# A change to a kernel

A Trainium2 kernel in Tile. Each change is traced through the code before it is run; then its result is given, and at the end why.

## The inputs

From the reference program:

~~~python
D_MODEL = 1024
BATCH = 1
SEQ = 512
DEPTH = 1
DEC_BATCH = 1
DEC_SEQ = 1024
PAST_LEN = 128
HEAD_DIM = 128
A_Q_HEADS = 8
A_KV_HEADS = 2
A_HALF_WINDOW = 128
A_BLOCK = 128
B_GROUPS = ((128, 1), (512, 4), (2048, 16))
B_HEADS = 4
B_BLOCK = 64
D_FF = 4 * D_MODEL
ROPE_THETA = 10000.0
EPS = 1e-6
NEG = -1e30
A_Q = A_Q_HEADS * HEAD_DIM
A_KV = A_KV_HEADS * HEAD_DIM
B_W = B_HEADS * HEAD_DIM
N_B = len(B_GROUPS)
D_IN = A_Q + 2 * A_KV + 3 * N_B * B_W + 2 * D_MODEL
kernel_name = "hybrid_window_dilated_encoder"
_drawn_inputs = setup_inputs
def setup_inputs(seed: int = 0) -> dict:
    key = jax.random.key(seed)
    ks = jax.random.split(key, 14)
    f32 = jnp.float32
    def nrm(k, shape, scale):
        return jax.random.normal(k, shape, f32) * scale
    return {
        "x_prompt": nrm(ks[0], (BATCH, SEQ, D_MODEL), 1.0),
        "x_sample": nrm(ks[1], (DEC_BATCH, DEC_SEQ, D_MODEL), 1.0),
        "w_in": nrm(ks[2], (DEPTH, D_MODEL, D_IN), D_MODEL ** -0.5),
        "sink": nrm(ks[3], (DEPTH, A_Q_HEADS), 0.5),
        "w_a": nrm(ks[4], (DEPTH, A_Q, D_MODEL), A_Q ** -0.5),
        "w_b": nrm(ks[5], (DEPTH, B_W, D_MODEL), B_W ** -0.5),
        "w_o": nrm(ks[6], (DEPTH, D_MODEL, D_MODEL), D_MODEL ** -0.5),
        "g_pre_mix": 1.0 + nrm(ks[7], (DEPTH, D_MODEL), 0.1),
        "g_post_mix": 1.0 + nrm(ks[8], (DEPTH, D_MODEL), 0.1),
        "g_pre_mlp": 1.0 + nrm(ks[9], (DEPTH, D_MODEL), 0.1),
        "g_post_mlp": 1.0 + nrm(ks[10], (DEPTH, D_MODEL), 0.1),
        "w_1": nrm(ks[11], (DEPTH, D_MODEL, D_FF), D_MODEL ** -0.5),
        "w_2": nrm(ks[12], (DEPTH, D_FF, D_MODEL), D_FF ** -0.5),
    }
def setup_inputs(seed=0):
    import zlib
    import numpy as np
    out = dict(_drawn_inputs(seed))
    spreads = {}
    factors = {'sink': 8.0}
    for name, (base, spread) in spreads.items():
        noise = np.random.default_rng([zlib.crc32(name.encode()), seed]).standard_normal(out[name].shape)
        drawn = base * np.exp(spread * noise) if base else spread * noise
        out[name] = __import__('jax').numpy.asarray(drawn.astype(out[name].dtype))
    for name, factor in factors.items():
        out[name] = (out[name] * factor).astype(out[name].dtype)
    return out
~~~

## The kernel

This version passes the check below. Parts that the changes do not touch are left out, as marked.

~~~python
from contextlib import ExitStack
import numpy as np
import concourse.bass as bass
import concourse.tile as tile
from concourse import mybir
from concourse._compat import with_exitstack
F32 = mybir.dt.float32
F32R = mybir.dt.float32r
BF16 = mybir.dt.bfloat16
AF = mybir.ActivationFunctionType
ALU = mybir.AluOpType
PSUM = bass.MemoryType.PSUM
DRAM = bass.MemoryType.DRAM
D = 1024
HD = 128
P = 128
KT = D // P
DFF = 4096
# ... lines 19 to 22 left out
SEQS = (512, 1024)
BIG = 3.0e38
T = sum(SEQS)
OFF = (0, SEQS[0])
NT = T // 512
NR = T // P
def _table():
    half, L = HD // 2, max(SEQS)
    inv = np.power(np.float64(10000.0), -np.arange(half, dtype=np.float64) / half).astype(np.float32)
    ang = (np.arange(L, dtype=np.float32)[None, :] * inv[:, None]).astype(np.float32).astype(np.float64)
# ... lines 33 to 42 left out
    out += [band(p, p, 64), same(4)]
    return np.concatenate(out, 1).astype(np.float32)
M_A, M_1, M_2L, M_3L, M_2S, M_3S, M_END = np.cumsum([0, 384, 256, 384, 128, 128, 128]).tolist()
@with_exitstack
def encoder_kernel(ctx: ExitStack, tc: tile.TileContext, A: dict, outs: dict):
    nc = tc.nc
    w_in, w_a, w_b, w_o, w_1, w_2 = (A[k][0] for k in ("w_in", "w_a", "w_b", "w_o", "w_1", "w_2"))
    xs = [A[k][0].rearrange("(r p) d -> r p d", p=P) for k in ("x_prompt", "x_sample")]
    ys = [outs[k][0].rearrange("(r p) d -> r p d", p=P) for k in ("y_prompt", "y_sample")]
# ... lines 52 to 63 stand in the diff
    nc.sync.dma_start(ident, A["ident"])
    mhalf = fixed.tile([P, 1], F32, name="mhalf")
    nc.vector.memset(mhalf, -0.5)
    nsink = fixed.tile([P, AQ], F32, name="nsink")
    ones = fixed.tile([1, P], F32, name="ones")
    nc.vector.memset(ones, 1.0)
    def bcast(pool, src, n, name, **kw):
        t = pool.tile([P, n], F32, name=name, **kw)
        nc.sync.dma_start(t, bass.AP(tensor=src.tensor, offset=src.offset, ap=[[0, P], [1, n]]))
        return t
    def load_w(src, kt, cols):
        raw = wp.tile([P, kt, cols], F32, tag="raw", name="raw", bufs=2)
        wh = wp.tile([P, kt, cols], F32R, tag="wH", name="wH")
        wl = wp.tile([P, kt, cols], F32R, tag="wL", name="wL")
        nc.sync.dma_start(raw, src.rearrange("(k p) f -> p k f", p=P))
        nc.scalar.activation(wh, raw, AF.Copy)
        nc.gpsimd.tensor_sub(wl, raw, wh.bitcast(F32))
        return wh, wl
    def split(h, l, src):
        nc.scalar.activation(h, src, AF.Copy)
        nc.vector.tensor_sub(l, src, h.bitcast(F32))
    def mm3(out, sh, sl, mh, ml, first, last):
        nc.tensor.matmul(out, sh, mh, start=first, stop=False)
        nc.tensor.matmul(out, sh, ml, start=False, stop=False)
        nc.tensor.matmul(out, sl, mh, start=False, stop=last)
    def mm_tile():
        return ps.tile([P, 512], F32, tag="mm", name="mm")
    def rstd(st):
        nc.vector.tensor_scalar(st[:, 0:1], st[:, 0:1], 1.0 / D, EPS, op0=ALU.mult, op1=ALU.add)
        nc.gpsimd.tensor_tensor(st[:, 2:3], st[:, 0:1], mhalf, op=ALU.pow)
        return st[:, 2:3]
    def rms(pool, src, junk):
        st = pool.tile([P, 3], F32, tag="rs", name="rs", bufs=4)
        nc.scalar.activation(junk, src, AF.Square, accum_out=st[:, 0:1])
        return rstd(st)
    def to_T(pools, xn, hH, hL, cols):
        pts = [p.tile([P, 4, P], F32, tag=tag, name="pt", bufs=4 if tag == "py" else None) for p, tag in pools]
        for b, pt in enumerate(pts):
            for k in range(4):
                nc.tensor.transpose(pt[:, k, :], xn[:, (4 * b + k) * P:(4 * b + k + 1) * P], ident)
        for b, pt in enumerate(pts):
            split(hH[:, 4 * b:4 * b + 4, cols], hL[:, 4 * b:4 * b + 4, cols], pt)
    hpool = tc.alloc_tile_pool(name="hT", bufs=1, reuse_waits="tile")
    hH = hpool.tile([P, KT, T], F32R, name="hH")
    hL = hpool.tile([P, KT, T], F32R, name="hL")
    psb = tc.alloc_tile_pool(name="psb", bufs=2, space=PSUM, reuse_waits="tile")
    aw = tc.alloc_tile_pool(name="aw", bufs=2, side="right", reuse_waits="tile")
    ST = [aw.tile([P, BH, 2, 3, L // P], F32, name=f"ST{i}", bufs=1) for i, L in enumerate(SEQS)]
    ST1 = [aw.tile([P, BH, 2, L // P], F32, name=f"ST1{i}", bufs=1) for i, L in enumerate(SEQS)]
    tab = aw.tile([P, 2, max(SEQS)], F32, name="tab", bufs=1)
    mask = aw.tile([P, M_END], F32, name="mask", bufs=1)
    def qk_tile(which, si, dt):
        return aw.tile([P, 2, SEQS[si]], dt, tag=f"{which}{si}", name=f"{which}{si}", bufs=1)
    held = {}
    def qk_held(which, si, dt):
        if (which, si, dt) not in held:
            held[which, si, dt] = qk_tile(which, si, dt)
        return held[which, si, dt]
    loads, units, last_use, due = [], [], [], []
    def add_load(src, kt, cols):
        loads.append((src, kt, cols))
        last_use.append(None)
        return len(loads) - 1
    def add_unit(ls, fn):
        for n in ls:
            last_use[n] = len(units)
        units.append(fn)
    raws, ws = {}, {}
    def start_load(n):
        src, kt, cols = loads[n]
        raws[n] = wp.tile([P, kt, cols], F32, tag="raw", name="raw", bufs=2)
        nc.sync.dma_start(raws[n], src.rearrange("(k p) f -> p k f", p=P))
    def end_load(n):
        src, kt, cols = loads[n]
        raw = raws.pop(n)
        wh = wp.tile([P, kt, cols], F32R, tag="wH", name="wH")
        wl = wp.tile([P, kt, cols], F32R, tag="wL", name="wL")
        for kk in (slice(0, 2), slice(2, 4)) if n < 2 else (slice(0, kt),):
            nc.scalar.activation(wh[:, kk], raw[:, kk], AF.Copy)
            (nc.vector if n == 1 and kk.start else nc.gpsimd).tensor_sub(wl[:, kk], raw[:, kk], wh[:, kk].bitcast(F32))
        ws[n] = wh, wl
    later = []
    def z_units(n, t, done):
        tk = slice(t * 512, (t + 1) * 512)
        st = {}
        def unit(k):
            if k == 0:
                st["p"] = mm_tile()
            wh, wl = ws[n]
# ... lines 153 to 157 left out
    def rope_units(n, t, which, plane, folded, out):
        si = int(t * 512 >= OFF[1])
        L = SEQS[si]
        R, b = L // P, (t * 512 - OFF[si]) // 512
        tk = slice(b * 512, (b + 1) * 512)
        def done(p):
            whole = qk_held(which, si, F32R if plane is None else F32)
            o = out[si] = whole if plane is None else whole[:, plane]
            zs = aw.tile([P, 512], F32, tag="zs", name="zs")
            zc = aw.tile([P, 512], F32, tag="zc", name="zc", bufs=1)
            ov, cv, sv = zc if plane is None else o[:, tk], zc, zs
            if folded:
                ov = o.rearrange("k (r p) -> k p r", p=P)[:, b * 512 // R:(b + 1) * 512 // R]
                cv, sv = (v.rearrange("k (p r) -> k p r", r=R) for v in (zc, zs))
            later.append(lambda: nc.vector.tensor_mul(zc, p, tab[:, 0, tk]))
            later.append(lambda: nc.vector.tensor_mul(zs[0:64], p[64:128], tab[64:128, 1, tk]))
            later.append(lambda: nc.vector.tensor_mul(zs[64:128], p[0:64], tab[0:64, 1, tk]))
            later.append(lambda: nc.vector.tensor_add(ov, cv, sv))
            if plane is None:
                later.append(lambda: nc.scalar.activation(o[:, 0, tk], zc, AF.Copy))
                later.append(lambda: nc.vector.tensor_sub(o[:, 1, tk], zc, o[:, 0, tk].bitcast(F32)))
        z_units(n, t, done)
    def gate_units(F):
        n = add_load(w_in[:, GB + F * P:GB + (F + 1) * P], KT, P)
        for t in range(NT):
            def done(p, t=t):
                gt = aw.tile([P, 512], F32, tag="zs", name="gt")
                evac(gt, p)
                nc.sync.dma_start(g_dr[F * P:(F + 1) * P, t * 512:(t + 1) * 512], gt)
# ... lines 187 to 196 left out
    def v_units(ls, kind, out, part=None):
        size = lambda s: len(range(s.start, s.stop, s.step or 1))
        todo = [[(si, j, pk)] for si in range(2) for j, pk in enumerate(picks(kind, si))]
# ... lines 200 to 207 left out
        while i < len(joined):
            grp = [joined[i]]
            one = lambda g: len(g) == 1 and size(g[0][2]) == P
# ... lines 211 to 215 left out
    def v_pair(ls, grp, out):
        st = {}
        def unit(jj, q):
# ... lines 219 to 223 left out
            for k in (2 * q, 2 * q + 1):
                wh, wl = ws[ls[k // 4]]
                mm3(st["p"][:m, jj, :], hH[:, k, pk], hL[:, k, pk], wh[:, k % 4, :], wl[:, k % 4, :],
                    k == 0, k == KT - 1)
            if jj == len(grp) - 1 and q == 3:
# ... lines 229 to 232 left out
                if len(grp) == 2:
                    si, j, _ = grp[0][0]
                    nc.scalar.copy(out[si][:, j:j + 2, :], p)
                else:
                    lo = 0
# ... lines 238 to 245 left out
    def evac(out, src):
        ev[0] += 1
        if ev[0] % 2:
            nc.scalar.copy(out, src)
        else:
            nc.vector.tensor_copy(out, src)
    def q_of(t, i):
        return t[:, i * P:(i + 1) * P]
    class Block:
        def __init__(self, hd, si, i):
            self.hd, self.si, self.i = hd, si, i
        def scores(self):
            kind, kT, qT, v, vc, head = (self.hd[x] for x in ("kind", "kT", "qT", "v", "vc", "head"))
            si, i = self.si, self.i
            L = SEQS[si]
# ... lines 261 to 268 left out
                st = aw.tile([P, 3], F32, tag="st", name="st", bufs=4)
# ... lines 270 to 309 left out
        def turn(self):
            sizes = self.sizes
            pt = psb.tile([P, len(sizes), P], F32, tag="pt", name="pt")
            self.pT = pT = aw.tile([P, len(sizes), P], F32, tag="pT", name="pT")
            a = 0
            for b, z in enumerate(sizes):
                nc.tensor.transpose(pt[:z, b, :], self.s[:, a:a + z], ident)
                a += z
            b = 0
            while b < len(sizes):
                e = b + 1
                while e < len(sizes) and sizes[e] == sizes[b]:
                    e += 1
                evac(pT[:sizes[b], b:e], pt[:sizes[b], b:e])
                b = e
# ... lines 325 to 344 left out
        for si, L in enumerate(SEQS):
            n = L // P
            tp = psb.tile([8 * n, P], F32, tag="pt", name="tp")
# ... lines 348 to 368 left out
    GB = AQ * HD + 2 * AKV * HD + 9 * 512
# ... lines 370 to 377 left out
        heads.append(dict(kind=kind, kT=kT, qT={}, v=v, vc=vc, head=head, row=o_row))
# ... lines 379 to 471 left out
    xt, xh = {}, (slice(0, 512), slice(512, D))
    def start_row(r):
        xt[r] = qk_held("kq"[r // 2 % 2], 1, F32)[:, r % 2]
        for cc in xh if r == 0 else (slice(0, D),):
            nc.sync.dma_start(xt[r][:, cc], row(xs, r)[:, cc])
    def norm_row(r):
        x = xt[r]
        junk = aw.tile([P, D], BF16, tag="zs", name="junk")
        if r:
            rs = rms(aw, x, junk)
        else:
            st = aw.tile([P, 3], F32, tag="rs", name="rs", bufs=4)
# ... lines 484 to 488 left out
            rs = rstd(st)
        for cc in (slice(0, D),) if r else xh:
# ... lines 491 to 501 left out
    for cc in xh:
# ... lines 503 to 532 left out
    slot = 0
# ... lines 534 to 557 left out
    pe.__exit__(None, None, None)
    aw.release()
    def gate(F, pool, tag, bufs):
        wh, wl = load_w(w_in[:, GB + F * P:GB + (F + 1) * P], KT, P)
        for t in range(NT):
            gt = pool.tile([P, 512], F32, tag=tag, name="gt", bufs=bufs)
            p = mm_tile()
            tk = slice(t * 512, (t + 1) * 512)
            for k in range(KT):
                mm3(p, wh[:, k], wl[:, k], hH[:, k, tk], hL[:, k, tk], k == 0, k == KT - 1)
            evac(gt, p)
            nc.sync.dma_start(g_dr[F * P:(F + 1) * P, t * 512:(t + 1) * 512], gt)
            yield
    mg = tc.alloc_tile_pool(name="mg", bufs=1, reuse_waits="tile")
    def merge(h, t):
        tk = slice(t * 512, (t + 1) * 512)
        si = int(t * 512 >= OFF[1])
        og = mg.tile([P, 3, 512], F32, tag="og", name="og")
        nc.sync.dma_start(og, o_dr.rearrange("(g p) f -> g p f", p=P)[AQ + h::BH, :, tk].rearrange("g p f -> p g f"))
        fb = mg.tile([P, 3, 512], F32, tag="fb", name="fb")
        src = f_dr[si][h, :, t * 512 - OFF[si]:(t + 1) * 512 - OFF[si]]
        nc.sync.dma_start(fb, bass.AP(tensor=src.tensor, offset=src.offset, ap=[[0, P]] + list(src.ap)))
# ... lines 580 to 582 left out
        nc.sync.dma_start(o_dr[(AQ + h) * P:(AQ + h + 1) * P, tk], og[:, 0])
    units = [(h, t) for t in range(NT) for h in range(BH)]
    for F in range(7, 16):
        for i, _ in enumerate(gate(F, mg, "gt", 2)):
            if units and (F + i) % 2:
                merge(*units.pop(0))
    mg.release()
    m1 = tc.alloc_tile_pool(name="m1", bufs=2, side="right", reuse_waits="tile")
    def load_o(j, t):
        oh = m1.tile([P, 512], F32R, tag="oH", name="oH", bufs=6)
        ol = m1.tile([P, 512], F32R, tag="oL", name="oL", bufs=6)
        raw = m1.tile([P, 512], F32, tag="ro", name="ro", bufs=3)
        nc.sync.dma_start(raw, o_dr[j * P:(j + 1) * P, t * 512:(t + 1) * 512])
        split(oh, ol, raw)
# ... lines 597 to 599 left out
    def sig(sg, b, F, t):
        nc.sync.dma_start(sg, g_dr[(b * KT + F) * P:(b * KT + F + 1) * P, t * 512:(t + 1) * 512])
        nc.scalar.activation(sg, sg, AF.Sigmoid)
        return sg
    hpool.release()
    psb.release()
    act = tc.alloc_tile_pool(name="act", bufs=3, reuse_waits="tile")
    pb = tc.alloc_tile_pool(name="pb", bufs=5, space=PSUM, reuse_waits="tile")
    def act_tile(dt=F32R):
        return (act.tile([P, KT, 512], dt, tag="aH", name="aH"), act.tile([P, KT, 512], dt, tag="aL", name="aL"))
    mT = []
    for t in range(NT):
        mH, mL = act_tile()
        mT.append((mH, mL))
        sa = [sg_tile(0) for _ in range(KT)]
        for br, (j0, j1), w in ((0, (0, AQ), w_a), (1, (AQ, AQ + BH), w_b)):
            acc = [mm_tile() if F < 3 else pb.tile([P, 512], F32, tag="m5", name="m5") for F in range(KT)]
            for j in range(j0, j1):
                wh, wl = load_w(w[(j - j0) * P:(j - j0 + 1) * P, :], 1, D)
                oh, ol = load_o(j, t)
                for F in range(KT):
                    fc = slice(F * P, (F + 1) * P)
                    mm3(acc[F], wh[:, 0, fc], wl[:, 0, fc], oh, ol, j == j0, j == j1 - 1)
            for F in range(KT):
                if br == 0:
                    sg = sig(sa[F], 0, F, t)
                    with tc.high_priority(400):
                        nc.vector.tensor_mul(sg, acc[F], sg)
                else:
                    sg = sig(sg_tile(1), 1, F, t)
                    with tc.high_priority(400):
                        nc.vector.tensor_mul(sg, acc[F], sg)
                    nc.vector.tensor_add(sa[F], sg, sa[F])
# ... lines 633 to 648 stand in the diff
            src, kt, cols = srcs[i]
            wraw[i] = wp.tile([P, kt, cols], F32, tag="raw", name="raw", bufs=2)
            nc.sync.dma_start(wraw[i], src.rearrange("(k p) f -> p k f", p=P))
    def w_split(i):
        if i < len(srcs):
            src, kt, cols = srcs[i]
            raw = wraw.pop(i)
            wh = wp.tile([P, kt, cols], F32R, tag="wH", name="wH")
            wl = wp.tile([P, kt, cols], F32R, tag="wL", name="wL")
            nc.scalar.activation(wh, raw, AF.Copy)
            nc.gpsimd.tensor_sub(wl, raw, wh.bitcast(F32))
            wsp[i] = wh, wl
    class Rows:
        def __init__(self, t):
            self.t = t
            self.sq = [yp.tile([P, 3], F32, tag="sq", name="sq", bufs=8) for _ in range(4)]
            self.yt = [yp.tile([P, D], F32, tag="yt", name="yt", bufs=4) for _ in range(4)]
            self.x, self.rs = {}, {}
        def squares(self, r, c, p, out=None):
            nc.scalar.activation(p if out is None else out, p, AF.Square, accum_out=self.sq[r][:, c:c + 1])
# ... lines 669 to 676 stand in the diff
                nc.gpsimd.tensor_add(st[:, 0:1], st[:, 0:1], st[:, 1:2])
            nc.gpsimd.tensor_scalar(st[:, 0:1], st[:, 0:1], 1.0 / D, EPS, op0=ALU.mult, op1=ALU.add)
            nc.gpsimd.tensor_tensor(st[:, 2:3], st[:, 0:1], mhalf, op=ALU.pow)
# ... lines 680 to 694 stand in the diff
            nc.scalar.activation(self.yt[r], self.x[r], AF.Square, accum_out=st[:, 0:1])
            return st
        def pre_factor(self, r, st):
            self.rs[r] = self.factor(st, False)
# ... lines 699 to 708 stand in the diff
    def py_tile(tag):
        if tag == "mm":
            return mm_tile()
        return pm.tile([P, 512], F32, tag=tag, name="py", bufs=4 if tag == "py" else 1)
    last = None
    mid = tc.manual_schedule()
    mid.__enter__()
    for i in range(3):
        w_start(i)
    w_split(0)
    w_split(1)
# ... lines 720 to 727 stand in the diff
        if last:
            for r in {0: (0, 1), 1: (2,), 2: (3,)}.get(spot, ()):
                last.first(r)
        w_split(i + 2)
        if last and spot < 4:
            last.second(spot)
        wh, wl = wsp.pop(i)
        mH, mL = mT[t]
        for r in (1, 2, 3, 0) if c and end else range(4):
            if kk == 0:
                py[c, r] = py_tile("py" if not c or (end and not r) else "mm" if r else "pt")
            rr = slice(r * P, (r + 1) * P)
            for k in range(2):
                K = 2 * kk + k
                mm3(py[c, r], mH[:, K, rr], mL[:, K, rr], wh[:, k], wl[:, k], K == 0, K == KT - 1)
        if last and 2 <= spot <= 5:
            last.turn(spot - 2, *(("mm", "mm") if spot < 4 else ("pt", "py") if end else ("py", "py")))
        for r in {3: (0, 1), 4: (2,), 5: (3,)}.get(spot, ()):
            cur.evac(r, 0, py[0, r])
        if spot == 7 and not end:
            for r in range(4):
                cur.load_x(r)
                cur.evac(r, 1, py[1, r])
# ... lines 751 to 918 stand in the diff
def kernel(**inputs):
    import concourse.bacc as _bacc
    from concourse.bass_utils import run_bass_kernel_spmd as _run
    nc = _bacc.Bacc("TRN2", target_bir_lowering=False, num_devices=1)
    given = {name: np.ascontiguousarray(inputs[name]) for name in _INS}
    given["ident"] = np.eye(P, dtype=np.float32)
    given["tab"] = _table()
    given["mask"] = _mask()
    arrays, args = {}, {}
    for name, a in given.items():
        arrays[f"in_{name}"] = a
        args[name] = nc.dram_tensor(f"in_{name}", a.shape, mybir.dt.from_np(a.dtype), kind="ExternalInput").ap()
    outs = {name: nc.dram_tensor(f"out_{name}", shape, F32, kind="ExternalOutput").ap() for name, shape in _OUTS}
# ... lines 932 to 934 left out
    return tuple(r.results[0][f"out_{name}"] for name, _ in _OUTS)
~~~

## The check

Each version is built for the chip and then run in the instruction-level simulator with its race detector on. The run must end, and the outputs must be finite and agree with the reference within bounds. A version can fail by a data race, a semaphore race, a deadlock, NaN or inf, wrong values, a read of memory that it has not written, or a refusal by the build. The simulator fills memory that was never written with NaN and refuses most reads of bytes that still belong to an earlier tile. Tile gives a tile its slot at its first write; tiles of one tag take their slots in the order in which the code first writes them, while other ready work may be reordered; a deadlock over slots is found when the kernel is built.

## Change 1, to the kernel above

~~~diff
--- before.py
+++ after.py
@@ -52,12 +52,14 @@
     R0 = SEQS[0] // P
     row = lambda v, r: v[0][r] if r < R0 else v[1][r - R0]
     fixed = ctx.enter_context(tc.tile_pool(name="fixed", bufs=1))
-    wp = ctx.enter_context(tc.tile_pool(name="wp", bufs=3))
+    wp = tc.alloc_tile_pool(name="wp", bufs=3)
     dram = ctx.enter_context(tc.tile_pool(name="dram", bufs=1, space=DRAM))
     ps = ctx.enter_context(tc.tile_pool(name="ps", bufs=3, space=PSUM))
     o_dr = dram.tile([(AQ + 3 * BH) * P, T], F32, name="o_dr")
     g_dr = dram.tile([2 * D, T], F32, name="g_dr")
     x2_dr = dram.tile([NR, P, D], F32, name="x2_dr")
+    h2_dr = dram.tile([NT, P, KT, 512], F32, name="h2_dr")
+    u_dr = dram.tile([DFF, T], F32, name="u_dr")
     f_dr = [dram.tile([BH, 3, L], F32, name=f"f_dr{i}") for i, L in enumerate(SEQS)]
     s_dr = [dram.tile([BH, 2, L], F32, name=f"s_dr{i}") for i, L in enumerate(SEQS)]
     ident = fixed.tile([P, P], F32, name="ident")
@@ -633,16 +635,12 @@
                     split(mH[:, F, :], mL[:, F, :], sa[F])
     pb.release()
     m1.release()
-    b4 = tc.alloc_tile_pool(name="b4", bufs=1, reuse_waits="tile")
     yp = tc.alloc_tile_pool(name="yp", bufs=1, side="right", reuse_waits="tile")
-    xp = tc.alloc_tile_pool(name="xp", bufs=2, reuse_waits="tile")
     pm = tc.alloc_tile_pool(name="pm", bufs=1, space=PSUM, reuse_waits="tile")
     gpm = bcast(yp, A["g_post_mix"], D, "gpm")
     g2 = bcast(yp, A["g_pre_mlp"], D, "g2")
-    h2 = [tuple(b4.tile([P, KT, 512], F32R, tag=k, name=k) for k in ("bH", "bL"))]
     steps = [(t, c, kk) for t in range(NT) for c in range(2) for kk in range(4)]
     srcs = [(w_o[kk * 256:(kk + 1) * 256, c * 512:(c + 1) * 512], 2, 512) for _, c, kk in steps]
-    srcs += [(w_1[:, 0:P], KT, P), (w_2[0:P, :], 1, D), (w_1[:, P:2 * P], KT, P)]
     wraw, wsp = {}, {}
     def w_start(i):
         if i < len(srcs):
@@ -669,8 +667,8 @@
         def evac(self, r, c, p):
             nc.scalar.copy(self.yt[r][:, c * 512:(c + 1) * 512], p)
             self.squares(r, c, p)
-        def load_x(self, r, at=None):
-            self.x[r] = (yp if r < 2 else xp).tile([P, D], F32, tag="xt", name="xt", bufs=2) if at is None else at
+        def load_x(self, r):
+            self.x[r] = yp.tile([P, D], F32, tag="xt", name="xt", bufs=4)
             nc.sync.dma_start(self.x[r], row(xs, 4 * self.t + r))
         def factor(self, st, both):
             if both:
@@ -680,15 +678,11 @@
             return st[:, 2:3]
         def post_factor(self, r):
             self.rs[r] = self.factor(self.sq[r], True)
-        def post(self, r, p=None):
+        def post(self, r):
             y = self.yt[r]
-            if p is None:
-                nc.vector.scalar_tensor_tensor(y, y, self.rs[r], gpm, op0=ALU.mult, op1=ALU.mult)
-            else:
-                for cc, src in ((slice(0, 512), y[:, 0:512]), (slice(512, D), p)):
-                    nc.vector.scalar_tensor_tensor(y[:, cc], src, self.rs[r], gpm[:, cc], op0=ALU.mult, op1=ALU.mult)
-        def add(self, r, eng):
-            eng.tensor_add(self.x[r], self.x[r], self.yt[r])
+            nc.vector.scalar_tensor_tensor(y, y, self.rs[r], gpm, op0=ALU.mult, op1=ALU.mult)
+        def add(self, r):
+            nc.vector.tensor_add(self.x[r], self.x[r], self.yt[r])
             nc.sync.dma_start(x2_dr[4 * self.t + r], self.x[r])
         def pre_squares(self, r):
             self.st = st = yp.tile([P, 3], F32, tag="rs", name="rs", bufs=4)
@@ -699,10 +693,16 @@
         def pre(self, r):
             nc.vector.scalar_tensor_tensor(self.yt[r], self.x.pop(r), self.rs[r], g2, op0=ALU.mult, op1=ALU.mult)
         def turn(self, r, *banks):
-            to_T([(ps if tag == "mm" else pm, tag) for tag in banks], self.yt[r], *h2[self.t], slice(r * P, (r + 1) * P))
+            hst = yp.tile([P, KT, P], F32, tag="hst", name="hst", bufs=2)
+            for b, tag in enumerate(banks):
+                pt = (ps if tag == "mm" else pm).tile([P, 4, P], F32, tag=tag, name="pt", bufs=4 if tag == "py" else None)
+                for k in range(4):
+                    nc.tensor.transpose(pt[:, k, :], self.yt[r][:, (4 * b + k) * P:(4 * b + k + 1) * P], ident)
+                evac(hst[:, 4 * b:4 * b + 4], pt)
+            nc.sync.dma_start(h2_dr[self.t][:, :, r * P:(r + 1) * P], hst)
         def first(self, r):
             self.post(r)
-            self.add(r, nc.vector)
+            self.add(r)
         def second(self, r):
             self.pre_factor(r, self.pre_squares(r))
             self.pre(r)
@@ -720,8 +720,6 @@
     for i, (t, c, kk) in enumerate(steps):
         end = t == NT - 1
         if (c, kk) == (0, 0):
-            if t:
-                h2.append(act_tile())
             cur, py = Rows(t), {}
         spot = 4 * c + kk
         w_start(i + 3)
@@ -751,168 +749,383 @@
                 cur.post_factor(r)
         if spot == 7:
             last = cur
-    xp.release()
-    ups = [tc.alloc_tile_pool(name="up", bufs=3, reuse_waits="tile")]
+    act.release()
+    wp.release()
     NC = DFF // P
-    un_ = [0]
-    def u_tile(w1, t, eng=nc.gpsimd, at=None, bank="mm"):
-        p = py_tile(bank)
-        for k in range(KT):
-            mm3(p, w1[0][:, k], w1[1][:, k], h2[t][0][:, k], h2[t][1][:, k], k == 0, k == KT - 1)
-        if at is None:
-            up = ups[un_[0] % 5 // 3]
-            un_[0] += 1
-            uh = up.tile([P, 512], F32R, tag="uH", name="uH")
-            ul = up.tile([P, 512], F32R, tag="uL", name="uL")
-        else:
-            uh, ul = at
-        v = ups[0].tile([P, 512], F32, tag="u", name="u", bufs=1)
-        nc.scalar.activation(v, p, AF.Relu)
-        if eng is nc.scalar:
-            eng.activation(v, v, AF.Square)
-        else:
-            eng.tensor_mul(v, v, v)
-        split(uh, ul, v)
-        return uh, ul
-    def mlp_row(r, us, w2s, early=False, first=False):
-        rr = slice(r % 4 * P, (r % 4 + 1) * P)
-        for half in range(2):
-            cc = slice(half * 512, (half + 1) * 512)
-            if not early:
-                p = pf.tile([P, 512], F32, tag="p2", name="p2")
+    HF = NC // 2
+    ws = tc.alloc_tile_pool(name="ws", bufs=1, reuse_waits="tile")
+    ma = tc.alloc_tile_pool(name="ma", bufs=1, reuse_waits="tile")
+    class Split:
+        def __init__(self):
+            self.at = {}
+        def get(self, name, k):
+            return self.at[name](k)
+    def hi_lo(pool, tag, shape, bufs):
+        return (pool.tile(shape, F32R, tag=f"{tag}H", name=f"{tag}H", bufs=bufs),
+                pool.tile(shape, F32R, tag=f"{tag}L", name=f"{tag}L", bufs=bufs))
+    def cut(dst, src, eng):
+        h, l = dst
+        nc.scalar.activation(h, src, AF.Copy)
+        eng.tensor_sub(l, src, h.bitcast(F32))
+    V, G = nc.vector, nc.gpsimd
+    def left(x, y, kt, ss, s4, out, tiles, eng, at):
+        a, b = slice(0, kt), slice(kt, 2 * kt)
+        def sums():
+            eng["S3"].tensor_sub(ss()[:, b], x()[:, a], y()[:, a])
+            eng["S1"].tensor_add(y()[:, a], y()[:, a], y()[:, b])
+            eng["S2"].tensor_sub(ss()[:, a], y()[:, a], x()[:, a])
+            eng["S4"].tensor_sub(s4(), x()[:, b], ss()[:, a])
+        def one(names, tag, src):
+            def go():
+                t = tiles(tag)
+                cut(t, src(), eng[names[0]])
+                for i, n in enumerate(names):
+                    out.at[n] = lambda k, i=i: (t[0][:, i * kt + k], t[1][:, i * kt + k])
+            return go
+        return [(at[0], sums), (at[1], one(("P1", "P2"), "wc", x)), (at[2], one(("P6", "P7"), "wc", ss)),
+                (at[3], one(("P5", "P4"), "wc", y)), (at[4], one(("P3",), "w4", s4))]
+    banks = {}
+    clock = [0]
+    class Quad:
+        def __init__(self, kt, width, done, lhs, rhs):
+            self.kt, self.width, self.done, self.lhs, self.rhs = kt, width, done, lhs, rhs
+        def bank(self):
+            name = min(banks, key=lambda n: banks[n][0])
+            pool, tag = banks[name][1:]
+            banks[name] = (1 << 30, pool, tag)
+            return name, pool.tile([P, 512], F32, tag=tag, name=tag, bufs=1)[:, :self.width]
+        def free(self, name):
+            clock[0] += 1
+            banks[name] = (clock[0],) + banks[name][1:]
+        def mul(self, p, name, first, last):
+            rhs = self.rhs()
+            for k in range(self.kt):
+                sh, sl = self.lhs.get(name, k)
+                mh, ml = rhs.get(name, k)
+                s, e = first and k == 0, last and k == self.kt - 1
+                nc.tensor.matmul(p, sh, mh, start=s, stop=False, skip_group_check=True)
+                nc.tensor.matmul(p, sh, ml, start=False, stop=False, skip_group_check=True)
+                nc.tensor.matmul(p, sl, mh, start=False, stop=e, skip_group_check=True)
+        def keep(self, name, src):
+            t = self.temp(name)
+            nc.scalar.copy(t, src)
+            return t
+        def step(self, name):
+            if name == "P1":
+                self.na, self.a = self.bank()
+                self.mul(self.a, "P1", True, True)
+                self.p1 = self.keep("p1", self.a)
+            elif name == "P2":
+                ne, e = self.bank()
+                self.mul(e, "P2", True, True)
+                self.done(11, self.p1, e)
+                self.free(ne)
+            elif name == "P6":
+                self.mul(self.a, "P6", False, True)
+                self.u2 = self.keep("u2", self.a)
+            elif name == "P7":
+                self.nb, self.b = self.bank()
+                self.mul(self.b, "P7", True, True)
+            elif name == "P5":
+                self.mul(self.a, "P5", False, True)
+                u4 = self.keep("u4", self.a)
+                self.done(22, u4, self.b)
+            elif name == "P4":
+                self.mul(self.b, "P4", False, True)
+                self.done(21, self.u2, self.b)
+                self.free(self.nb)
+            elif name == "P3":
+                self.mul(self.a, "P3", False, True)
+                self.done(12, None, self.a)
+                self.free(self.na)
+    def run(quads):
+        def groups(i, s):
+            if i < len(quads):
+                for at, fn in quads[i][1]:
+                    if at == s:
+                        fn()
+        for s in range(7):
+            groups(0, s)
+        for i in range(len(quads) + 1):
+            q = quads[i][0] if i < len(quads) else None
+            old = quads[i - 1][0] if i else None
+            for s, (who, name) in enumerate(((q, "P1"), (old, "P4"), (old, "P3"), (q, "P2"), (q, "P6"), (q, "P7"), (q, "P5"))):
+                if who:
+                    who.step(name)
+                if q:
+                    for fn in quads[i][2].get(s, ()):
+                        fn()
+                groups(i + 1, s)
+    last.load_x(0)
+    last.evac(0, 1, py[1, 0])
+    last.post_factor(0)
+    pm.release()
+    pw = tc.alloc_tile_pool(name="pw", bufs=1, space=PSUM, reuse_waits="tile")
+    for r in range(5):
+        banks[f"pw{r}"] = (0, pw, f"w{r}")
+    def mv1_groups(t, pool, out):
+        made = {}
+        def start():
+            for n in range(3):
+                made[n] = hi_lo(pool, f"m{n}", [P, 4, 2, 256], 1)
+            made[3] = hi_lo(pool, "m3", [P, 4, 256], 1)
+            for names, n, i in ((("P1", 0, 0), ("P5", 0, 1), ("P2", 1, 0), ("P3", 1, 1), ("P6", 2, 0), ("P7", 2, 1))):
+                out.at[names] = lambda k, n=n, i=i: (made[n][0][:, k, i], made[n][1][:, k, i])
+            out.at["P4"] = lambda k: (made[3][0][:, k], made[3][1][:, k])
+        def load(k):
+            made["raw", k] = raw = ws.tile([P, 2, 512], F32, tag="hr", name="hr", bufs=1)
+            nc.sync.dma_start(raw, h2_dr[t][:, k::4])
+        def sums(k):
+            raw = made["raw", k]
+            x, y = raw[:, 0], raw[:, 1]
+            lo, hi = slice(0, 256), slice(256, 512)
+            made["ss", k] = ss = ws.tile([P, 2, 256], F32, tag="hs", name="hs", bufs=1)
+            V.tensor_sub(ss[:, 1], y[:, hi], x[:, hi])
+            V.tensor_sub(x[:, hi], x[:, hi], x[:, lo])
+            V.tensor_sub(ss[:, 0], y[:, hi], x[:, hi])
+        def part(k, n):
+            at = lambda tl: tuple(v[:, k] for v in tl)
+            if n == 3:
+                t4 = ws.tile([P, 256], F32, tag="h4", name="h4", bufs=1)
+                G.tensor_sub(t4, made["raw", k][:, 1, 0:256], made["ss", k][:, 0])
+                cut(at(made[3]), t4, V)
             else:
-                p = py_tile("py")
-            for i, ((uh, ul), (wh, wl)) in enumerate(zip(us, w2s)):
-                mm3(p, uh[:, rr], ul[:, rr], wh[:, 0, cc], wl[:, 0, cc], i == 0, i == len(us) - 1)
-            if early:
-                nc.scalar.copy(acc[r][:, cc], p)
-            elif first:
-                evac(acc[r][:, cc], p)
+                src = made["ss", k] if n == 2 else made["raw", k][:, n].rearrange("p (i c) -> p i c", i=2)
+                cut(at(made[n]), src, V if n else G)
+        g = [start]
+        for k in range(4):
+            g += [lambda k=k: load(k), lambda k=k: sums(k), lambda k=k: part(k, 0), lambda k=k: part(k, 1),
+                  lambda k=k: part(k, 3), lambda k=k: part(k, 2)]
+        return g
+    def small(names, width):
+        def temp(self_name):
+            return ws.tile([P, 512], F32, tag=self_name, name=self_name, bufs=1)[:, :width]
+        return temp
+    E1 = {"S3": G, "S1": G, "S2": V, "S4": V, "P1": G, "P6": G, "P5": V, "P3": V}
+    def quad1(t, f, rhs):
+        st = {}
+        lhs = Split()
+        def load():
+            for n, c in (("x", f), ("y", f + HF)):
+                st[n] = ws.tile([P, KT, P], F32, tag="raw", name="raw", bufs=4)
+                nc.sync.dma_start(st[n], w_1[:, c * P:(c + 1) * P].rearrange("(k p) f -> p k f", p=P))
+        def room():
+            st["ss"] = ws.tile([P, KT, P], F32, tag="ss", name="ss", bufs=2)
+            st["s4"] = ws.tile([P, 4, P], F32, tag="s4", name="s4", bufs=2)
+        def tiles(tag):
+            return hi_lo(ws, tag, [P, KT, P] if tag == "wc" else [P, 4, P], 4 if tag == "wc" else 2)
+        def done(which, kept, p):
+            c, half = (f if which < 20 else f + HF), (which % 10 - 1)
+            if which in (11, 21):
+                pass
+            key = "uc" if which < 20 else "ud"
+            if key not in st:
+                st[key] = ws.tile([P, 512], F32, tag=key, name=key, bufs=2)
+                st[key, "n"] = 0
+            cc = slice(half * 256, half * 256 + 256)
+            u = st[key][:, cc]
+            if which == 12:
+                nc.scalar.activation(u, p, AF.Relu)
+                V.tensor_mul(u, u, u)
             else:
-                nc.vector.tensor_add(acc[r][:, cc], acc[r][:, cc], p)
-    def load_w2(c):
-        return load_w(w_2[c * P:(c + 1) * P, :], 1, D)
-    spare = act_tile(F32)
-    acc = [v.rearrange("p (r h) c -> p r (h c)", h=2)[:, r] for v in spare for r in range(4)]
-    w1, w2 = wsp[len(steps)], wsp[len(steps) + 1]
+                V.tensor_add(u, kept, p)
+                V.scalar_tensor_tensor(u, u, 0.0, u, op0=ALU.max, op1=ALU.mult)
+            st[key, "n"] += 1
+            if st[key, "n"] == 2:
+                nc.sync.dma_start(u_dr[c * P:(c + 1) * P, t * 512:(t + 1) * 512], st[key])
+        q = Quad(4, 256, done, lhs, lambda: rhs)
+        q.temp = small(None, 256)
+        g = [(0, room)] + left(lambda: st["x"], lambda: st["y"], 4, lambda: st["ss"], lambda: st["s4"], lhs, tiles, E1,
+                               (0, 2, 4, 6, 6))
+        return q, g, load
+    rhs1 = [Split() for _ in range(NT)]
+    todo = [quad1(t, f, rhs1[t]) for t in range(NT) for f in range(HF)]
+    prep = mv1_groups(0, ma, rhs1[0])
+    todo[0][2]()
+    for g in prep[:2]:
+        g()
+    todo[1][2]()
+    for g in prep[2:]:
+        g()
+    extra = [dict() for _ in todo]
+    def put(i, s, fn):
+        extra[i].setdefault(s, []).append(fn)
+    for i in range(len(todo)):
+        if i + 2 < len(todo):
+            put(i, 0, todo[i + 2][2])
     for r in range(4):
-        last.squares(r, 1, py[1, r], last.yt[r][:, 512:])
-    for r in range(4):
-        last.load_x(r, acc[r + 4] if r > 1 else None)
-    for r in range(4):
-        last.post_factor(r)
-    last.post(0, py[1, 0])
-    last.add(0, nc.vector)
-    last.pre_factor(0, last.pre_squares(0))
-    last.post(1, py[1, 1])
-    last.add(1, nc.gpsimd)
-    u = [u_tile(w1, 0, nc.scalar, bank="pt")]
-    last.pre(0)
-    last.post(2, py[1, 2])
-    last.add(2, nc.vector)
-    u.append(u_tile(w1, 1, nc.scalar, bank="py"))
-    last.turn(0, "mm", "mm")
-    mlp_row(0, [u[0]], [w2], True)
-    last.pre_factor(1, last.pre_squares(1))
-    last.pre(1)
-    mlp_row(1, [u[0]], [w2], True)
-    last.pre_factor(2, last.pre_squares(2))
-    last.post(3, py[1, 3])
-    last.add(3, nc.vector)
-    last.pre(2)
-    mlp_row(2, [u[0]], [w2], True)
-    mlp_row(3, [u[0]], [w2], True)
-    last.turn(1, "mm", "mm")
-    last.pre_factor(3, last.pre_squares(3))
-    last.pre(3)
-    for r in range(4, 8):
-        if r > 5:
-            last.turn(r - 4, "mm", "mm")
-        mlp_row(r, [u[1]], [w2], True)
-    w_split(len(steps) + 2)
-    u.append(u_tile(w1, 2, nc.scalar))
-    mid.__exit__(None, None, None)
-    yp.release()
-    pm.release()
-    pf = tc.alloc_tile_pool(name="pf", bufs=5, space=PSUM, reuse_waits="tile")
-    ups.append(tc.alloc_tile_pool(name="up1", bufs=2, reuse_waits="tile"))
+        def tail_a(r=r):
+            last.load_x(r)
+            last.evac(r, 1, py[1, r])
+            last.post_factor(r)
+        if r:
+            put(0, 1 + r, tail_a)
+        put(1, 1 + r, lambda r=r: last.first(r))
+        put(2, 1 + r, lambda r=r: last.second(r))
+        put(3, 1 + r, lambda r=r: last.turn(r, "mm", "mm"))
+    right = {}
+    def swap():
+        yp.release()
+        right["mb"] = tc.alloc_tile_pool(name="mb", bufs=1, side="right", reuse_waits="tile")
+    put(4, 0, swap)
+    for t in (1, 2):
+        n = len(mv1_groups(t, ma, Split()))
+        for j in range(n):
+            def later_(t=t, j=j):
+                if j == 0:
+                    right["g", t] = mv1_groups(t, right["mb"] if t == 1 else ma, rhs1[t])
+                right["g", t][j]()
+            i0 = (t - 1) * HF + 5
+            put(i0 + j // 3, 1 + 2 * (j % 3), later_)
+    rhs2 = [Split() for _ in range(8)]
+    pools = {}
+    def load2(j, kk):
+        ts = []
+        for h in range(2):
+            raw = pools["s"].tile([P, 2, 512], F32, tag="raw", name="raw", bufs=3)
+            f = 16 * h + 2 * j + kk
+            nc.sync.dma_start(raw, w_2[f * P:(f + 1) * P, :].rearrange("p (i c) -> p i c", i=2))
+            ts.append(raw)
+        pools["raw", j, kk] = ts
+    def mv2_groups(j):
+        out = rhs2[j]
+        made = {}
+        def start(n):
+            mp = pools["m"]
+            if n < 3:
+                made[n] = tuple(mp.tile([P, 2, 2, 512], F32R, tag="mp", name="mp", bufs=10) for _ in range(2))
+                for i, name in enumerate((("P1", "P5"), ("P2", "P3"), ("P6", "P7"))[n]):
+                    out.at[name] = lambda k, n=n, i=i: (made[n][0][:, k, i], made[n][1][:, k, i])
+            else:
+                made[3] = tuple(mp.tile([P, 2, 512], F32R, tag="m4", name="m4", bufs=4) for _ in range(2))
+                out.at["P4"] = lambda k: (made[3][0][:, k], made[3][1][:, k])
+        def sums(kk):
+            x, y = pools["raw", j, kk]
+            made["ss", kk] = ss = pools["s"].tile([P, 2, 512], F32, tag="ws", name="wss", bufs=2)
+            G.tensor_sub(ss[:, 1], y[:, 1], x[:, 1])
+            G.tensor_sub(x[:, 1], x[:, 1], x[:, 0])
+            V.tensor_sub(ss[:, 0], y[:, 1], x[:, 1])
+        def part(kk, n):
+            if n not in made:
+                start(n)
+            at = tuple(v[:, kk] for v in made[n])
+            x, y = pools["raw", j, kk]
+            if n == 3:
+                t4 = pools["s"].tile([P, 512], F32, tag="w4s", name="w4s", bufs=1)
+                V.tensor_sub(t4, y[:, 0], made["ss", kk][:, 0])
+                cut(at, t4, G)
+            else:
+                cut(at, made["ss", kk] if n == 2 else (x, y)[n], V if n else G)
+        g = []
+        for kk in range(2):
+            g += [lambda kk=kk: load2(j, kk), lambda kk=kk: sums(kk), lambda kk=kk: part(kk, 0), lambda kk=kk: part(kk, 1),
+                  lambda kk=kk: part(kk, 3)]
+        g += [lambda kk=kk: part(kk, 2) for kk in range(2)]
+        return g
+    E2 = {"S3": G, "S1": G, "S2": V, "S4": V, "P1": V, "P6": V, "P5": V, "P3": G}
+    rows_of = u_dr.rearrange("(h j k p) t -> j h p k t", h=2, j=8, p=P)
+    rss = {}
+    def quad2(j, rp):
+        st = {}
+        lhs = Split()
+        tk = slice(rp * 256, rp * 256 + 256)
+        def load():
+            st["raw"] = raw = pools["s"].tile([P, 4, 256], F32, tag="raw", name="uraw", bufs=3)
+            for h in range(2):
+                nc.sync.dma_start(raw[:, 2 * h:2 * h + 2], rows_of[j, h][:, :, tk])
+        def room():
+            st["ss"] = pools["s"].tile([P, 4, P], F32, tag="us", name="us", bufs=1)
+            st["s4"] = pools["s"].tile([P, 2, P], F32, tag="u4", name="u4s", bufs=1)
+        def tiles(tag):
+            return hi_lo(pools["s"], tag, [P, 4, P] if tag == "wc" else [P, 2, P], 4 if tag == "wc" else 2)
+        def done(which, kept, p):
+            r, cc = 2 * rp + which // 20, slice((which % 10 - 1) * 512, (which % 10) * 512)
+            y = acc[r][:, cc]
+            if j == 0:
+                if which == 12:
+                    nc.scalar.copy(y, p)
+                else:
+                    V.tensor_add(y, kept, p)
+            else:
+                if kept is not None:
+                    G.tensor_add(y, y, kept)
+                V.tensor_add(y, y, p)
+        q = Quad(2, 512, done, lhs, lambda: rhs2[j])
+        def temp(name):
+            return pools["s"].tile([P, 512], F32, tag=name, name=name, bufs=1)
+        q.temp = temp
+        g = [(0, room)] + left(lambda: st["raw"][:, :, 0:P], lambda: st["raw"][:, :, P:], 2, lambda: st["ss"],
+                               lambda: st["s4"], lhs, tiles, E2, (0, 2, 4, 6, 6))
+        return q, g, load
+    todo1 = todo
+    run([(q, g, x) for (q, g, _), x in zip(todo1, extra)])
+    right["mb"].release()
+    ma.release()
+    ws.release()
+    pools["s"] = sp = tc.alloc_tile_pool(name="sp", bufs=1, reuse_waits="tile")
+    pools["m"] = mp = tc.alloc_tile_pool(name="mp", bufs=1, reuse_waits="tile")
     ap_ = tc.alloc_tile_pool(name="acc", bufs=1, side="right", reuse_waits="tile")
-    acc += [ap_.tile([P, D], F32, name=f"acc{r}") for r in range(8, NR)]
+    acc = [ap_.tile([P, D], F32, name=f"acc{r}") for r in range(NR)]
     gpf = bcast(ap_, A["g_post_mlp"], D, "gpf")
-    for c in range(NC - 2):
-        w2 = load_w2(c) if c else w2
-        w1 = load_w(w_1[:, (c + 1) * P:(c + 2) * P], KT, P) if c else wsp[len(steps) + 2]
-        un = []
-        for t in range(NT):
-            un.append(u_tile(w1, t))
-            if c == NC - 3 and t == NT - 1:
-                break
-            for r in range(4 * t, 4 * t + 4) if c or t == NT - 1 else ():
-                mlp_row(r, [u[t]], [w2], first=c == 0)
-        held, u = u[-1], un
-    w2s = [load_w2(NC - 2)]
-    w1 = load_w(w_1[:, (NC - 1) * P:], KT, P)
-    w2s.append(load_w2(NC - 1))
-    un = [u_tile(w1, 0, nc.scalar)]
-    xr = b4.tile([P, 4, D], F32, tag="bH", name="xr")
-    w2x = b4.tile([P, 3, 1, D], F32R, tag="bL", name="w2x")
-    raw = wp.tile([P, 1, D], F32, tag="raw", name="raw", bufs=2)
-    nc.sync.dma_start(raw[:, 0], w_2[(NC - 3) * P:(NC - 2) * P, :])
-    nc.scalar.activation(w2x[:, 0], raw, AF.Copy)
-    nc.gpsimd.tensor_sub(w2x[:, 1], raw, w2x[:, 0].bitcast(F32))
-    rss = {}
     def squares(r):
         st = ap_.tile([P, 4], F32, tag="rs", name="rs", bufs=4)
-        junk = ups[0].tile([P, D], BF16, tag="u", name="junk", bufs=1)
-        if r < NR - 1:
-            nc.scalar.activation(junk, acc[r], AF.Square, accum_out=st[:, 0:1])
-            return st
-        for half in range(2):
-            cc = slice(half * 512, (half + 1) * 512)
-            nc.scalar.activation(junk[:, cc], acc[r][:, cc], AF.Square, accum_out=st[:, half:half + 1])
-        nc.gpsimd.tensor_add(st[:, 0:1], st[:, 0:1], st[:, 1:2])
+        junk = sp.tile([P, D], BF16, tag="ws", name="junk", bufs=2)
+        nc.scalar.activation(junk, acc[r], AF.Square, accum_out=st[:, 0:1])
         return st
     def factor(r, st):
         nc.gpsimd.tensor_scalar(st[:, 0:1], st[:, 0:1], 1.0 / D, EPS, op0=ALU.mult, op1=ALU.add)
         nc.gpsimd.tensor_tensor(st[:, 2:3], st[:, 0:1], mhalf, op=ALU.pow)
         rss[r] = st[:, 2:3]
-    def finish(r):
+    def finish(r, xr):
         c0, c1 = slice(0, 512), slice(512, D)
         for cc in (c0, c1):
             nc.vector.scalar_tensor_tensor(acc[r][:, cc], acc[r][:, cc], rss[r], gpf[:, cc], op0=ALU.mult, op1=ALU.mult)
         for cc, eng in ((c0, nc.gpsimd), (c1, nc.vector)):
-            eng.tensor_add(acc[r][:, cc], acc[r][:, cc], xr[:, r % 4, cc])
+            eng.tensor_add(acc[r][:, cc], acc[r][:, cc], xr[:, cc])
         for cc in (c1, c0):
             nc.sync.dma_start(row(ys, r)[:, cc], acc[r][:, cc])
-    ctx.enter_context(tc.manual_schedule())
-    un.append(u_tile(w1, 1, nc.scalar, (w2x[:, 2, 0, 0:512], w2x[:, 2, 0, 512:])))
-    un_[0] += 1
-    for r in range(4):
-        nc.sync.dma_start(xr[:, r], x2_dr[r])
-    for t in range(NT):
-        for r in range(4 * t, 4 * t + 4):
-            if t == NT - 1:
-                mlp_row(r, [held, u[t], un[t]], [(w2x[:, 0], w2x[:, 1])] + w2s)
-            else:
-                mlp_row(r, [u[t], un[t]], w2s)
-            st = squares(r)
-            if r == NR - 1:
-                factor(r, st)
-            if r:
-                finish(r - 1)
-                if r + 3 < NR:
-                    nc.sync.dma_start(xr[:, (r - 1) % 4], x2_dr[r + 3])
-            if r < NR - 1:
-                factor(r, st)
-            if r == 3:
-                un.append(u_tile(w1, 2, nc.scalar))
-    finish(NR - 1)
-    pf.release()
+    todo = [quad2(j, rp) for j in range(8) for rp in range(6)]
+    extra = [dict() for _ in todo] + [dict()]
+    prep = mv2_groups(0)
+    todo[0][2]()
+    for g in prep:
+        g()
+    todo[1][2]()
+    for i in range(len(todo)):
+        if i + 2 < len(todo):
+            put(i, 0, todo[i + 2][2])
+    for j in range(1, 8):
+        n = 12
+        gs = {}
+        def later2(j=j, k=0, gs=gs):
+            if not gs:
+                gs[0] = mv2_groups(j)
+            gs[0][k]()
+        spots = [(0, 3), (1, 1), (1, 3), (1, 5), (2, 1), (2, 3), (3, 1), (3, 3), (3, 5), (4, 1), (5, 6), (5, 6)]
+        for k, (q, s) in enumerate(spots):
+            put(6 * (j - 1) + q, s, lambda later2=later2, k=k: later2(k=k))
+    xrs = {}
+    def load_xr(rp):
+        xrs[rp] = mp.tile([P, 2, D], F32, tag="mp", name="xr", bufs=10)
+        nc.sync.dma_start(xrs[rp], x2_dr[2 * rp:2 * rp + 2].rearrange("r p d -> p r d"))
+    def end_a(r):
+        factor(r, squares(r))
+    for rp in range(6):
+        put(42 + max(rp - 1, 0), 1, lambda rp=rp: load_xr(rp))
+        if rp < 5:
+            put(43 + rp, 3, lambda rp=rp: end_a(2 * rp + 1))
+            put(43 + rp, 4, lambda rp=rp: end_a(2 * rp))
+            put(43 + rp, 5, lambda rp=rp: finish(2 * rp + 1, xrs[rp][:, 1]))
+            put(43 + rp, 6, lambda rp=rp: finish(2 * rp, xrs[rp][:, 0]))
+    run([(q, g, x) for (q, g, _), x in zip(todo, extra)])
+    for r in (11, 10):
+        end_a(r)
+        finish(r, xrs[5][:, r - 10])
+    mid.__exit__(None, None, None)
+    pw.release()
     ap_.release()
-    ups[1].release()
-    ups[0].release()
-    b4.release()
-    act.release()
+    mp.release()
+    sp.release()
 _INS = ["x_prompt", "x_sample", "w_in", "sink", "w_a", "w_b", "w_o", "g_pre_mix", "g_post_mix",
         "g_pre_mlp", "g_post_mlp", "w_1", "w_2"]
 _OUTS = [("y_prompt", (1, 512, 1024)), ("y_sample", (1, 1024, 1024))]
~~~

### Trace

1. The diff, in order.
 - `wp` becomes `tc.alloc_tile_pool`; DRAM tiles `h2_dr` and `u_dr` are added.
 - `b4`, `xp`, `h2` and the three w_1/w_2 entries of `srcs` go.
 - `load_x`, `post` and `add` are simplified; `xt` has 4 slots in `yp`.
 - `turn` evacuates into `hst` (2 slots) and stores to `h2_dr`.
 - `act` and `wp` are released, and pools `ws`, `ma`, `pw`, `mb` are made.
 - The MLP becomes seven-product block products: `left`, `Quad`, `run`, `mv1_groups`, `quad1`.
 - The second half uses `sp`, `mp`, `ap_`, `mv2_groups`, `quad2`, and then the ending rows.

2. Algebra. In `left`, x holds A11, A12 and y holds A21, A22. The code forms S3=A11-A21, S1=A21+A22, S2=S1-A11, S4=A12-S2. In `mv1_groups`, T3=B22-B12, T1=B12-B11, T2=B22-T1, and `t4` = B21-T2, which has the opposite sign to the usual T4. `done` takes 11 = P1+P2, 22 = (P1+P6+P5)+P7, 21 = (P1+P6)+P7+P4 and 12 = P1+P6+P5+P3. With the negated T4, the plus on P4 is right. S3 is computed before S1 overwrites `y[:, a]`. The values agree.

3. PSUM. `pw` has 5 banks and `ps` has 3, so 8. Does a bank get lost? In a quad, `a` lives from step 0 to step 2 of the next trip, `b` from step 5 to step 1 of the next, and `e` only during step 3. At most three are taken, out of five. P6, P5 and P3 add with `start=False` into a bank whose P1 set the bits. The Trainium skill's PSUM page states that such a matmul adds where the bit is set, and that a synchronised read of a partial sum is allowed. No other group opens in that bank before `free`. Closed.

4. Tail of the o-projection. With `end` and c=1, `py[1, 0]` is in "py" of `pm`; rows 1 to 3 are in "mm". `last.evac(0, 1, py[1, 0])` precedes `pm.release()`. The other three are evacuated at quad 0, steps 2 to 4, and the turns that reuse "mm" come at quad 3. `yp.release()` is at quad 4 step 0, after the last turn at quad 3 step 4. Ordered.

5. `h2_dr` and `u_dr`: who writes before the reads? h2 of t=0 is stored during t=1, t=1 during t=2, and t=2 in quad 3. They are loaded before quad 0, from quad 5 and from quad 21 respectively. The m0..m3 slots of `ma` are rewritten from quad 22, while the t=0 quads end with P3 of quad 15 in trip 16. `u_dr` is stored when both halves of `uc` or `ud` are done, all traced before the second `run`.

6. First half, `wc` with 4 slots and three tiles per quad. Quad i+1 takes one at steps 2, 4, 6 of quad i. The fourth-previous tiles are P5/P4 of quad i-1 (last used at step 1), P1/P2 of quad i (step 3) and P6/P7 of quad i (step 5). Each is free in time. `raw` with 4 holds quads i+1 and i+2. `p1`, `u2`, `u4` with one slot each are read before their next write. The s4 tile there has its own tag, "s4", with 2 slots. Closed for `ws`.

7. Space in the first half. `ws`: 16+8+4+32+8+6+8+4+2+1 = 89 KiB; `ma` 56; `mb` 56: 201 KiB, 205,824 bytes. The `fixed` tiles visible add ident 512 and ones 512 bytes plus small columns, so about 207,000 against about 208 KiB. It fits. Second half: `sp` about 50, `mp` 96, `ap_` about 52: 198 KiB, which also fits.

8. Second half, tags of `pools["s"]`. `room` takes `tag="u4", name="u4s", bufs=1` for `s4`. The `temp` of `quad2` takes `tag=name`, `bufs=1`, and `step` calls `self.keep("u4", self.a)`. So S4 and the kept U4 share one tag with a single slot. Do their lives overlap?
 - The places are `(0, 2, 4, 6, 6)`: `sums` of quad i+1 writes `s4()` in `groups(i + 1, 0)`, and its only reader, the `("P3",)` cut, runs in `groups(i + 1, 6)`.
 - Before trip 0, quad 0's groups 0 to 6 run whole, so S4 of quad 0 is written and read. Fine.
 - Trip 0, step 0: S4 of quad 1 is written by `V.tensor_sub` and takes the slot.
 - Trip 0, step 6: first `who.step("P5")`, whose `keep` does `nc.scalar.copy(t, src)` into the U4 tile. It needs the slot that S4 of quad 1 holds.
 - The slot is released after the P3 cut of quad 1, whose first instruction is `nc.scalar.activation(h, src, AF.Copy)`, written later in the same step, because `groups(i + 1, s)` follows the step.

9. Could another order open it? Both are ScalarE instructions, and the Trainium skill states that queue is strict FIFO, so the copy ahead of the cut can never see the release. A free scheduler could lift the cut over the copy, but this code lies between `mid.__enter__()` of `tc.manual_schedule()` and `mid.__exit__`, which comes after the second `run`. The written order is then kept. The copy waits for the cut, and the cut stands behind the copy. A middle trip, i=20, gives the same cycle with S4 of quad 21; in the last with a P5 step, i=47, there is no quad 48, so none arises. The first cycle is at trip 0.

10. "raw" of `sp` has 3 slots for `uraw` and the w_2 pairs. At trip 0 step 3, `load2(1, 0)` wants two while `uraw` of quads 1 and 2 are held: four tiles for three slots. The second DMA waits for the cuts of quad 1 at step 6. Those are on other queues than sync, so by engine order alone this is only late; if the builder takes the whole text in one order, it is a second slot cycle of the same kind.

11. `wc` in `sp` repeats step 6. `ss` there (tag "us", 1 slot) is written at step 0 and read at step 4 by the P6/P7 cut, before the next write. The ending rows: row 2rp+1 finishes at step 1 and row 2rp at step 2 of the following trip, and `end_a` is at steps 3 and 4. Both hold.

12. Weighing: algebra, banks, space and DRAM order hold. The shared "u4" slot closes a cycle on ScalarE in the first trip of the second half, on any run that keeps the manual order. The forecast is a deadlock over slots, found by the build; the remaining doubt is whether the manual order is kept strictly.

Verdict before the run: it deadlocks (chance of passing: 6 in 100).

### Result

The version deadlocked.

~~~text
DeadlockException: Deadlock detected!
Tile raw_20783 (needed by I-20784, InstDMACopy from kernel.py::987) is waiting for a slot of tag 'raw' (without tag= or offset=, a tile's tag is its name) of pool 'sp' (bufs=3); all of that tag's slots are held by raw_20781, uraw_20726, uraw_20760.
Tile u4_20810 (needed by I-20811, InstTensorCopy from kernel.py::811) is waiting for a slot of tag 'u4' (without tag= or offset=, a tile's tag is its name) of pool 'sp' (bufs=1); all of that tag's slots are held by u4s_20764.
If the tiles on a line above must be live at the same time, raise bufs= for their tag or give some of them another tag.
  line 1145, in kernel: with tile.TileContext(nc) as tc:
~~~

## Trying a fix

Step 8 found it: `u4_20810`, the kept U4, wants the one slot of 'u4' in 'sp' that `u4s_20764`, S4 of quad 1, holds. Step 10 found the accompanying wait: `raw_20783` against `raw_20781`, `uraw_20726` and `uraw_20760`. S4 needs its own tag; 'raw' needs four slots.

~~~diff
--- before.py
+++ after.py
@@ -983,5 +983,5 @@
         ts = []
         for h in range(2):
-            raw = pools["s"].tile([P, 2, 512], F32, tag="raw", name="raw", bufs=3)
+            raw = pools["s"].tile([P, 2, 512], F32, tag="raw", name="raw", bufs=4)
             f = 16 * h + 2 * j + kk
             nc.sync.dma_start(raw, w_2[f * P:(f + 1) * P, :].rearrange("p (i c) -> p i c", i=2))
@@ -1031,10 +1031,10 @@
         tk = slice(rp * 256, rp * 256 + 256)
         def load():
-            st["raw"] = raw = pools["s"].tile([P, 4, 256], F32, tag="raw", name="uraw", bufs=3)
+            st["raw"] = raw = pools["s"].tile([P, 4, 256], F32, tag="raw", name="uraw", bufs=4)
             for h in range(2):
                 nc.sync.dma_start(raw[:, 2 * h:2 * h + 2], rows_of[j, h][:, :, tk])
         def room():
             st["ss"] = pools["s"].tile([P, 4, P], F32, tag="us", name="us", bufs=1)
-            st["s4"] = pools["s"].tile([P, 2, P], F32, tag="u4", name="u4s", bufs=1)
+            st["s4"] = pools["s"].tile([P, 2, P], F32, tag="s4", name="u4s", bufs=1)
         def tiles(tag):
             return hi_lo(pools["s"], tag, [P, 4, P] if tag == "wc" else [P, 2, P], 4 if tag == "wc" else 2)
~~~

With its own tag, S4 no longer blocks the U4 copy. Four 'raw' slots cover two `uraw` and two w_2 tiles, the most held at once. The cost is 1 KiB plus 4 KiB: `sp` about 55, with `mp` 96 and `ap_` 52 about 203 KiB, and roughly 1 KiB in `fixed`, below 208. The ten 'mp' slots also recount cleanly. The risk left is values or a race, which the deadlock kept from being checked. Chance of passing: 77 in 100.

The patched version passed the check.

The patched version passed the check; it was not run on a chip. Giving S4 the tag "s4" cures the fault. No order is added and no part of the change is given up, at a cost of 5 KiB in `sp`. "'raw' needs four slots" is not shown: by engine order the second w_2 tile would only wait for the P5/P4 cut of quad 1 once the U4 copy is free. No run tested the new tag without the two `bufs=4` lines, or those lines without the tag.

## Why change 1 failed

The rule on slots comes from the message: a tile's first write waits for a free slot of its tag, so the last read of the holder whose slot it needs must not stand behind that write on one in-order queue. Under `tc.manual_schedule()` the written order is that queue's order. Before the change neither S4 nor a kept product existed, so neither could hold a slot that the other needed.

On a chip. The build stops while the instructions are being ordered, so no program exists and nothing reaches a chip.

The trace in hindsight. The forecast was right. Step 8 decided it, and step 9 rightly ruled out another order. Step 10 found the second wait, "four tiles for three slots"; its "only late" alternative stays open, since the cut that would free the slot stands behind the blocked U4 copy, and the patched version changed the tag and the slot count together. The doubt in step 12 on manual order is settled: the build stopped.

Step 5, "h2 of t=0 is stored during t=1, t=1 during t=2", holds in the code, since `last.turn` runs in the next tile's steps.

To carry over. In a hand-ordered Tile schedule, when a helper builds tags from names (`tag=name`), list every tile that lands on each tag of the pool, with the tag's slots, and check that no holder's last use has to wait, by queue order or through data, for the first write of the tile that needs its slot. A last use that is merely written later, on a queue that this write does not hold up, only makes the write late.
